# A change to a kernel

A Trainium2 kernel in raw Bass. Each change is traced through the code before it is run; then its result is given, and at the end why.

## The inputs

From the reference program:

~~~python
D_MODEL = 1024
BATCH = 1
SEQ = 2048
DEPTH = 1
CHUNK = 64
N_META = 16
Q_BLOCK = 128
MIX_WIDTH = D_MODEL
EPS = 1e-6
NEG = -1e30
DA_HEADS = 4
DA_WIDTH = MIX_WIDTH // 2
DA_V_DIM = DA_WIDTH // DA_HEADS
DA_HEAD_DIM = DA_V_DIM // 2
DA_QK = DA_HEADS * 2 * DA_HEAD_DIM
MLA_HEADS = 4
MLA_WIDTH = MIX_WIDTH - DA_WIDTH
MLA_V = MLA_WIDTH // MLA_HEADS
MLA_NOPE = 128
MLA_ROPE = 64
MLA_Q_RANK = D_MODEL // 4
MLA_KV_RANK = D_MODEL // 8
ROPE_THETA = 10000.0
IN_SIZES = (DA_QK, DA_QK, DA_WIDTH, MLA_Q_RANK, MLA_KV_RANK, MLA_ROPE)
IN_WIDTH = sum(IN_SIZES)
IN_SPLITS = tuple(int(s) for s in np.cumsum(IN_SIZES)[:-1])
D_FF = 4 * D_MODEL
kernel_name = "hymba_diffattn_mla_sandwich_block"
_drawn_inputs = setup_inputs
def setup_inputs(seed: int = 0) -> dict:
    key = jax.random.key(seed)
    ks = jax.random.split(key, 24)
    f32 = jnp.float32
    def nrm(k, shape, scale):
        return jax.random.normal(k, shape, f32) * scale
    def gain(k, shape):
        return 1.0 + 0.02 * jax.random.normal(k, shape, f32)
    return {
        "x": nrm(ks[0], (BATCH, SEQ, D_MODEL), 1.0),
        "meta_tokens": nrm(ks[1], (N_META, D_MODEL), 1.0),
        "g_attn_pre": gain(ks[2], (DEPTH, D_MODEL)),
        "w_in": nrm(ks[3], (DEPTH, D_MODEL, IN_WIDTH), D_MODEL ** -0.5),
        "da_lambda_q1": nrm(ks[4], (DEPTH, DA_HEAD_DIM), 0.1),
        "da_lambda_k1": nrm(ks[5], (DEPTH, DA_HEAD_DIM), 0.1),
        "da_lambda_q2": nrm(ks[6], (DEPTH, DA_HEAD_DIM), 0.1),
        "da_lambda_k2": nrm(ks[7], (DEPTH, DA_HEAD_DIM), 0.1),
        "g_da_sub": gain(ks[8], (DEPTH, DA_V_DIM)),
        "g_mla_q": gain(ks[9], (DEPTH, MLA_Q_RANK)),
        "w_mla_q_up": nrm(ks[10], (DEPTH, MLA_Q_RANK, MLA_HEADS * (MLA_NOPE + MLA_ROPE)), MLA_Q_RANK ** -0.5),
        "g_mla_kv": gain(ks[11], (DEPTH, MLA_KV_RANK)),
        "w_mla_kv_up": nrm(ks[12], (DEPTH, MLA_KV_RANK, MLA_HEADS * (MLA_NOPE + MLA_V)), MLA_KV_RANK ** -0.5),
        "w_o": nrm(ks[13], (DEPTH, MIX_WIDTH, D_MODEL), MIX_WIDTH ** -0.5),
        "g_attn_post": gain(ks[14], (DEPTH, D_MODEL)),
        "g_mlp_pre": gain(ks[15], (DEPTH, D_MODEL)),
        "w_ff1": nrm(ks[16], (DEPTH, D_MODEL, D_FF), D_MODEL ** -0.5),
        "w_ff2": nrm(ks[17], (DEPTH, D_FF, D_MODEL), D_FF ** -0.5),
        "g_mlp_post": gain(ks[18], (DEPTH, D_MODEL)),
    }
def setup_inputs(seed=0):
    import zlib
    import numpy as np
    out = dict(_drawn_inputs(seed))
    spreads = {}
    factors = {'g_da_sub': 26.389,
     'g_mla_q': 8.0,
     'g_mla_kv': 8.0,
     'g_attn_post': 10.396,
     'g_mlp_pre': 38.593,
     'g_mlp_post': 62.882,
     'da_lambda_k1': 4.626,
     'da_lambda_q2': 4.882}
    for name, (base, spread) in spreads.items():
        noise = np.random.default_rng([zlib.crc32(name.encode()), seed]).standard_normal(out[name].shape)
        drawn = base * np.exp(spread * noise) if base else spread * noise
        out[name] = __import__('jax').numpy.asarray(drawn.astype(out[name].dtype))
    for name, factor in factors.items():
        out[name] = (out[name] * factor).astype(out[name].dtype)
    return out
~~~

## The kernel

This version passes the check below. Parts that the changes do not touch are left out, as marked.

~~~python
import math
from contextlib import ExitStack
import numpy as np
import concourse.bass as bass
from concourse import mybir
F32 = mybir.dt.float32
F32R = mybir.dt.float32r
ALU = mybir.AluOpType
ACT = mybir.ActivationFunctionType
AX = mybir.AxisListType
P = 128
D = 1024
# ... lines 13 to 16 left out
NT = SEQ // P
KD = D // P
# ... lines 19 to 21 left out
DA_H, DA_HD, DA_V = 4, 64, 128
MLA_H, NOPE, ROPE, MLA_V = 4, 128, 64, 128
# ... lines 24 to 32 left out
LP = 2176
# ... lines 34 to 37 left out
ds = bass.ds
def f32(ap):
    return ap.bitcast(F32)
# ... lines 41 to 45 left out
def aligned(nc, ctx, name, shape, dt=F32, side="left"):
    n = math.prod(shape[1:])
    tile = ctx.enter_context(nc.sbuf_tensor(name, [shape[0], n + -n % (P if n >= P else 32)], dt, side=side))[:, 0:n]
    names = ["a", "b", "c", "d"][:len(shape) - 1]
    return tile if len(names) == 1 else tile.rearrange(f"p ({' '.join(names)}) -> p {' '.join(names)}", **dict(zip(names, shape[1:])))
class Memory:
    def __init__(self, nc, ctx, used):
        self.nc, self.ctx, self.used, self.sems = nc, ctx, used, []
# ... lines 54 to 56 left out
    def sb(self, name, shape, dt=F32):
        return aligned(self.nc, self.ctx, name, shape, dt)
    def ps(self, name, cols=512):
        return self.ctx.enter_context(self.nc.psum_tensor(name, [P, cols], F32))
    def sem(self, name):
        self.sems.append(self.nc.alloc_semaphore(name))
        return self.sems[-1]
# ... lines 64 to 71 left out
        self.w_hi, self.w_lo = (mem.sb(f"w_{s}", [P, 2, KD * P], F32R) for s in ("hi", "lo"))
        self.o_hi, self.o_lo = (mem.sb(f"o_{s}", [P, L], F32R) for s in ("hi", "lo"))
# ... lines 74 to 76 left out
        for sem in self.stored:
            engine.wait_ge(sem, 32 * 2 * DA_W // P)
def in_proj(nc, io, scr, u_hi, u_lo, ident, g_col, eps, cv_w, up, shared):
    NM, NQ, FIRST, STEP = 2 * DA_W // P, len(EVEN_CHUNKS), 2, 2
# ... lines 81 to 85 left out
        mem = Memory(nc, ctx, io.used)
# ... lines 87 to 95 left out
        ps = [mem.ps(f"qk_ps{q}") for q in range(NQ - 1)] + [pt[0][:, 0:512]]
        const_loaded, eps_ready = mem.sem("ni_const_loaded"), mem.sem("ni_eps_ready")
# ... lines 98 to 103 left out
        sums_ready, hi_ready, lo_ready = (mem.sem(f"qk_{s}_ready") for s in ("sums", "hi", "lo"))
# ... lines 105 to 117 left out
                def load(n):
                    if n >= NX:
                        sp.wait_ge(xn_ready, n - NX + 1)
                    r0, rows = TILES[n]
                    sp.dma_start(xt[0:rows, n % NX, :], io.meta if n == 0 else io.x[0, r0 - META:r0 - META + rows, :]).then_inc(x_loaded[n % NX], 16)
# ... lines 123 to 194 left out
                def split(m, u):
                    act.wait_ge(w_gained, m + 1)
                    if not (isinstance(m, int) and m < FIRST):
                        act.wait_ge(sums_ready, NQ * FIRST - 1 if isinstance(m, int) and m == FIRST else NQ * (m - 1))
                    act.activation(weights(w_hi, u), w_raw[:, u], ACT.Copy).then_inc(w_hi_ready, 1)
# ... lines 200 to 254 left out
                def split(m, u):
                    dve.wait_ge(w_hi_ready, m + 1)
                    dve.tensor_tensor(weights(w_lo, u), w_raw[:, u], f32(weights(w_hi, u)), ALU.subtract).then_inc(w_lo_ready, 1)
# ... lines 258 to 302 left out
                def sums(bank, u, c0, n):
                    for k in range(KD):
                        for i, (w, a) in enumerate(((w_hi, u_hi), (w_hi, u_lo), (w_lo, u_hi))):
                            t = pe.matmul(bank[:, 0:n], weights(w, u)[:, k], a[:, k, c0:c0 + n],
                                          start=(k == 0 and i == 0), stop=(k == KD - 1 and i == 2))
                    t.then_inc(sums_ready, 1)
                def product(m, u):
                    pe.wait_ge(w_lo_ready, m + 1)
                    for q, (c0, n) in enumerate(EVEN_CHUNKS):
                        if isinstance(m, int) and m == FIRST:
                            pe.wait_ge(lo_ready, NQ * FIRST - (1 if q == 0 else 0))
                        else:
                            pe.wait_ge(lo_ready, NQ * (m - 1) + q + 1)
                        sums(ps[q], u, c0, n)
# ... lines 317 to 343 left out
        mem = Memory(nc, ctx, io.used)
# ... lines 345 to 355 left out
        ps = [mem.ps(f"cv_ps{i}") for i in range(2)]
# ... lines 357 to 360 left out
        sums_ready, ssq_ready, root_ready, rstd_ready = (mem.sem(f"cv_{s}_ready") for s in ("sums", "ssq", "root", "rstd"))
# ... lines 362 to 411 left out
                def split(g):
                    if g >= NP:
                        act.wait_ge(w_gained, 1)
                        if g < 2 * NP - 1:
                            act.wait_ge(w_read, g - NP + 1)
                        else:
                            act.wait_ge(sums_ready, N)
                    q = g % NP
                    act.activation(quarter_of(w_hi, q), cv_w[:, q * KP:(q + 1) * KP], ACT.Copy).then_inc(w_hi_ready, 1)
# ... lines 421 to 462 left out
                def split(g):
                    q = g % NP
                    dve.wait_ge(w_hi_ready, g + 1)
                    dve.tensor_tensor(quarter_of(w_lo, q), cv_w[:, q * KP:(q + 1) * KP], f32(quarter_of(w_hi, q)),
                                      ALU.subtract).then_inc(w_lo_ready, 1)
# ... lines 468 to 545 left out
    sb = lambda name, shape: aligned(nc, ctx, f"up_{name}", shape, side="right")
# ... lines 547 to 557 left out
        src = io.w_q_up[0, k * P:(k + 1) * P, :].rearrange("p (h n) -> p h n", h=MLA_H)
        to = up.q_raw[:, k]
        swapped = to[:, NQF + NR:WQ].rearrange("p (h n) -> p h n", h=MLA_H)
        for dst, part in ((to[:, 0:NQF].rearrange("p (h n) -> p h n", h=MLA_H), src[:, :, 0:NOPE]),
                          (to[:, NQF:NQF + NR].rearrange("p (h n) -> p h n", h=MLA_H), src[:, :, NOPE:NOPE + ROPE]),
                          (swapped[:, :, 0:HALF], src[:, :, NOPE + HALF:NOPE + ROPE]),
                          (swapped[:, :, HALF:ROPE], src[:, :, NOPE:NOPE + HALF])):
# ... lines 565 to 567 left out
        src = io.w_kv_up[0].rearrange("p (h n) -> p h n", h=MLA_H)
        for part in range(2):
# ... lines 570 to 572 left out
def mla_up(nc, io, scr, ident, up, ahead):
    KQ = QR // P
    NPC = SEQ // 512
    with ExitStack() as ctx:
        mem = Memory(nc, ctx, io.used)
# ... lines 578 to 591 left out
        NB = 8
        ps = [mem.ps(f"mu_ps{i}") for i in range(NB)]
# ... lines 594 to 597 left out
        sums_ready, rot_ready, fold_hi_ready = (mem.sem(f"mu_{s}_ready") for s in ("sums", "rot", "fold_hi"))
# ... lines 599 to 610 left out
        WO_AT = {jobs.index(("rope", piece, 0)): piece - 1 for piece in (1, 2)}
        takers, taken_by, outs = [], [], []
        bank, first_banks = 0, []
# ... lines 614 to 780 left out
    sb = lambda name, shape, dt: aligned(nc, ctx, f"ahead_{name}", shape, dt)
# ... lines 782 to 796 left out
    for j, src in enumerate((scr.qk_hi, scr.qk_lo)):
# ... lines 798 to 804 left out
    for j, src in enumerate((scr.qk_hi, scr.qk_lo)):
# ... lines 806 to 818 left out
        self.o_out = right(ctx, "o_out", [P, 2, 512])
# ... lines 820 to 824 left out
def attention(nc, io, scr, ident, ahead, latent):
    H = DA_H
# ... lines 827 to 829 left out
    with ExitStack() as ctx:
        mem = Memory(nc, ctx, io.used)
# ... lines 832 to 837 left out
        second, o_out = latent.second, latent.o_out
        NPT = 8
        NTB = 3
# ... lines 841 to 850 left out
        ps_t = [mem.ps(f"da_ps_t{i}") for i in range(NTB)]
# ... lines 852 to 940 left out
            return [("product" if t < tiles_of(g) else "out", b, g) + ((t,) if t < tiles_of(g) else ())
                    for b, g in groups for t in range(tiles_of(g) + 1)]
# ... lines 943 to 967 left out
        with nc.Block() as block:
# ... lines 969 to 1139 left out
            def _(pe):
# ... lines 1141 to 1167 left out
                def product(h, g, t, **at):
                    n, rows_of = kt_base[g] + t, key_cols(t)[1]
                    pe.wait_ge(copied, NKT * h + n + 1)
                    if t == 0:
                        pe.wait_ge(v_loaded[0], 32 * (h + 1))
                        if not (isinstance(h, int) and h == 0 and g == 0):
                            pe.wait_ge(o_copied, NG * h + g)
                    elif t % 4 == 1 and t > 1:
                        pe.wait_ge(v_loaded[t // 4], 16 * (h + 1))
                    c0 = P * first_tile(g, t)
                    pe.matmul(ps_o[:, c0:512], v_meta[:, :] if t == 0 else v[:, t - 1], pT[0:rows_of, n % NPT, c0:512],
                              start=t == 0, stop=t == tiles_of(g) - 1).then_inc(pv_done, 1)
                heads(pe, {"chunk": scores, "turn": turn, "product": product})
class MixStart:
    W_AHEAD, W_IN_WALK = 4, 2
    def __init__(self, nc, mem, ctx, wide, latent):
        right = lambda name, shape, dt=F32: aligned(nc, ctx, name, shape, dt, side="right")
        self.v_raw = right("ml_v_raw", [P, NT + 1, P])
        self.qs, self.o_out = latent.qs, latent.o_out
# ... lines 1187 to 1193 stand in the diff
        self.w_gained, self.w_hi_ready, self.w_lo_ready = (mem.sem(f"mo_{s}") for s in ("w_gained", "w_hi_ready", "w_lo_ready"))
        self.sq_ready, self.mean_ready, self.log_ready, self.rstd_ready, self.normed = (
            mem.sem(f"mo_y_{s}") for s in ("sq", "mean", "log", "rstd", "normed"))
# ... lines 1197 to 1203 left out
def latent_attention(nc, io, scr, ident, work, ahead, mix):
    H = MLA_H
    NG = NT // 4
    scale = MLA_SCALE
    with ExitStack() as ctx:
        mem = Memory(nc, ctx, io.used)
        keys, rope_keys = ahead.keys[:, 0::2, :], ahead.keys[:, 1::2, :]
        qs, v_raw, o_out = mix.qs, mix.v_raw, mix.o_out
# ... lines 1212 to 1217 left out
        NTB = 3
# ... lines 1219 to 1221 left out
        sq, y_rstd, ones = bias[:, 0:512], bias[:, 512:1024], bias[:, 1024:1024 + P]
# ... lines 1223 to 1230 left out
        ps_t = [mem.ps(f"ml_ps_t{i}") for i in range(NTB)]
# ... lines 1232 to 1309 left out
            return [("product" if t < tiles_of(g) else "out", b, g) + ((t,) if t < tiles_of(g) else ())
                    for b, g in groups for t in range(tiles_of(g) + 1)]
# ... lines 1312 to 1577 left out
GROUPS = (16, 16, 8, 8, 8, 8)
FF1_GROUPS = 2
KH = KD // 2
KINDS = ("p1", "p5", "p6", "p3", "p7", "p2", "p4")
# ... lines 1582 to 1593 left out
def moving_source(io, scr, g, kind):
    if kind in SUMS:
        return scr.t[g, SUMS[kind]]
    return quarter(io, scr, g, *{"p1": (0, 0), "p2": (1, 0), "p3": (1, 1)}[kind])
class Ring:
    JOBS = {2: 1, 6: 2, 10: 3, 19: 4, 23: 5}
    def __init__(self, nc, mem):
# ... lines 1601 to 1618 stand in the diff
        return self.tile[self.slot("moving", g, kind)][:, :, :]
    def load(self, sp, source, *name):
        slot = self.slot(*name)
        sp.dma_start(self.tile[slot][:, :, :], source).then_inc(self.loaded[slot], 16)
    def wait_loaded(self, engine, *name):
        engine.wait_ge(self.loaded[self.slot(*name)], 16 * self.count[name])
# ... lines 1625 to 1627 left out
    for i, place in enumerate(((0, 0), (0, 1), (1, 1))):
# ... lines 1629 to 1631 left out
    for i, (slot, kind) in enumerate(((0, "p5"), (1, "p7"))):
# ... lines 1633 to 1639 left out
    sp.dma_start(scr.t[g, SUMS["p6"]], ring.tile[2][:, :, :]).then_inc(ring.t_stored, 16)
def store_last_sum(sp, scr, ring, g):
    sp.wait_ge(ring.t_made, ring.sums_before(g) + 4)
    sp.dma_start(scr.t[g, SUMS["p4"]], ring.tile[0][:, :, :]).then_inc(ring.t_stored, 16)
# ... lines 1644 to 1659 left out
def stationary_tiles(nc, mem):
    raw = Arrays()
    raw.tile = mem.sb("st_raw", [P, 2, 2, KD, P])
    raw.loaded = [mem.sem(f"st_raw_loaded{u}") for u in range(2)]
    return raw
def load_stationary(sp, io, scr, raw, n):
    u, g = n % 2, group_of(n)
    at = n - first_of(g)
    for r in range(2):
        if g < FF1_GROUPS:
            c0 = (2 * at + r) * P
            src = io.w_ff1.rearrange("a (k p) n -> p (a k) n", p=P)[:, :, c0:c0 + P]
        else:
            m0 = KD * (g - FF1_GROUPS)
            src = scr.hid[2 * at + r, :, m0:m0 + KD, :]
# ... lines 1675 to 1686 stand in the diff
                engine.wait_ge(sem, 16 * NT // 2)
def mix_out(nc, io, scr, work, ident, ring, raw, early, mix):
    with ExitStack() as ctx:
        mem = Memory(nc, ctx, io.used)
# ... lines 1691 to 1709 stand in the diff
        x_loaded = [mem.sem(f"mo_x_loaded{u}") for u in range(2)]
        sq_ready, mean_ready, y_log_ready, y_rstd_ready, y_normed = mix.sq_ready, mix.mean_ready, mix.log_ready, mix.rstd_ready, mix.normed
        y_hi_ready, y_lo_ready, mix_ready = mix.y_hi_ready, mix.y_lo_ready, mem.sem("mo_mix_ready")
        stat_step = mem.sem("mo_stat_step")
# ... lines 1714 to 1719 stand in the diff
            with engine.Fori(2, FIRST_SUM // 2) as j:
# ... lines 1721 to 1724 left out
        FIRST_SUM = 11
        with nc.Block() as block:
            @block.sync
            def _(sp):
                def load_x(t, u):
# ... lines 1730 to 1742 stand in the diff
                for n in range(2):
                    load_stationary(sp, io, scr, raw, n)
                def body(s, u, nth, prep, post, first):
# ... lines 1746 to 1757 left out
                    if isinstance(s, int) and s == FIRST_SUM:
                        for v in range(2):
                            sp.wait_ge(u_stored[v], 16 * len(range(v, s - 2, 2)))
                        load_first_quarters(sp, io, scr, ring, 0)
# ... lines 1762 to 1774 stand in the diff
            def _(pool):
                pool.memset(ones[:, :], 1.0 / DA_V).then_inc(const_set, 1)
# ... lines 1777 to 1787 left out
            def _(act):
                act.wait_ge(const_set, 2)
                def split_w(k):
# ... lines 1791 to 1796 stand in the diff
                    act.wait_ge(stat_step, n + 1)
                    act.activation(stat[:, u, at + 1:at + 2], stat[:, u, at:at + 1], ACT.Ln, bias=eps[:, :], scale=1.0 / D).then_inc(stat_step, 1)
                    act.wait_ge(stat_step, n + 2)
                    act.activation(stat[:, u, at + 2:at + 3], stat[:, u, at + 1:at + 2], ACT.Exp, scale=-0.5).then_inc(stat_step, 1)
                def body(s, u, nth, prep, post, first):
                    if post:
                        act.wait_ge(mix_ready, s - 1)
                        rstd(ps_m[u][:, :], s, u, 0)
                    if prep:
# ... lines 1806 to 1815 stand in the diff
                    if prep:
                        act.wait_ge(mean_ready, s + 1)
                        act.activation(y_rstd[:, :], ps_r[:, :], ACT.Ln, bias=eps[:, :]).then_inc(y_log_ready, 1)
                        act.wait_ge(y_log_ready, s + 1)
                        act.activation(y_rstd[:, :], y_rstd[:, :], ACT.Exp, scale=-0.5).then_inc(y_rstd_ready, 1)
                        act.wait_ge(y_normed, s + 1)
                        act.activation(y_hi[u], y[:, u], ACT.Copy).then_inc(y_hi_ready, 1)
# ... lines 1823 to 1834 stand in the diff
                            dve.wait_ge(h_stored[u], 16 * (nth - 1))
# ... lines 1836 to 1841 left out
                        dve.tensor_tensor(h[:, u], h[:, u], xres[:, u], ALU.add).then_inc(h_ready, 1)
                    if prep:
                        dve.wait_ge(y_rstd_ready, s + 1)
                        dve.tensor_tensor(y[:, u, 0:DA_H], y[:, u, 0:DA_H], y_rstd[:, :].rearrange("p (f t) -> p f t", f=DA_H),
# ... lines 1846 to 1865 stand in the diff
                            split_w(k)
                dve.wait_ge(const_loaded, 32)
                steps(dve, body)
            @block.tensor
            def _(pe):
                pe.wait_ge(const_set, 2)
                def product(s, u, half):
                    cols = slice(512 * half, 512 * half + 512)
                    for k in range(KD):
                        if isinstance(s, int) and s == 1 and half == 0:
                            pe.wait_ge(w_lo_ready, k + 1)
                        for i, (a, w) in enumerate(((y_hi, w_hi), (y_hi, w_lo), (y_lo, w_hi))):
# ... lines 1878 to 1883 stand in the diff
                        pe.wait_ge(y_lo_ready, s)
                        if not isinstance(s, int) or s >= 3:
                            pe.wait_ge(post_ready, s - 2)
                        product(s, u, 0)
                    if prep:
                        pe.wait_ge(sq_ready, s + 1)
# ... lines 1890 to 1895 stand in the diff
                            pe.wait_ge(u_ready, s - 2)
                        for k in range(KD):
                            m = pe.transpose(ps_t[:, k * P:(k + 1) * P], hn[:, u, k * P:(k + 1) * P], ident[:, :])
                        m.then_inc(hT_ready, 1)
                steps(pe, body)
def mlp(nc, io, scr, ring, raw, early, wide):
    NFF1 = first_of(FF1_GROUPS)
    PLAIN, SUMMED = first_of(FF1_GROUPS + 1), first_of(len(GROUPS) - 1)
# ... lines 1904 to 1913 stand in the diff
        eps = mem.sb("ff_eps", [P, 1])
        sq = mem.sb("ff_sq", [P, 2, 2, 2])
        stat = mem.sb("ff_stat", [P, 2, 3, 2])
        g_post = ring.tile[0][:, 0:2, :]
# ... lines 1918 to 1929 stand in the diff
        hid_ready = mem.sem("ff_hid_ready")
        stored, added, totalled, out_added = ({s: [mem.sem(f"ff_{what}_{s}_{u}") for u in range(2)] for s in PIECES}
                                              for what in ("stored", "added", "totalled", "out_added"))
        eps_set, gain_loaded, last_loaded = (mem.sem(f"ff_{s}") for s in ("eps_set", "gain_loaded", "last_loaded"))
# ... lines 1934 to 1959 left out
        def nth(n, first=0):
# ... lines 1961 to 1982 left out
        with nc.Block() as block:
            @block.sync
            def _(sp):
# ... lines 1986 to 2021 left out
                def middle(n):
# ... lines 2023 to 2036 left out
                    if n == SUMMED + 1:
                        sp.wait_ge(mv_lo_ready, all_made)
                        sp.dma_start(g_post, io.g_mlp_post.broadcast_to([P, D]).rearrange("p (h n) -> p h n", h=2)).then_inc(gain_loaded, 16)
                        early.wait_stored(sp, early.h_stored)
                        for name in last_sum:
                            sp.wait_ge(added[name][LAST % 2], nth(LAST - GROUPS[-1], PLAIN))
# ... lines 2043 to 2049 stand in the diff
                        store("c21", n - 1)
                    if n >= 0 and n + 2 <= LAST:
# ... lines 2052 to 2099 left out
            def _(act):
                def split(kind, n):
                    if kind in ps_sum:
                        act.wait_ge(sum_made, sum_count("p3", n))
                    else:
                        act.wait_ge(raw.loaded[n % 2], 2 * nth(n))
                    if n:
# ... lines 2107 to 2113 stand in the diff
                def take(kind, n, tile, bank, taken, free=None):
                    act.wait_ge(product_done, done(kind, n))
# ... lines 2116 to 2146 left out
                    act.activation(stat[:, u, 2, r0:r1], stat[:, u, 1, r0:r1], ACT.Exp, scale=-0.5).then_inc(rstd_ready, 1)
                act.wait_ge(eps_set, 1)
# ... lines 2149 to 2162 stand in the diff
                        moving("p2", 0)
                        split("p2", 0)
# ... lines 2165 to 2199 left out
            def _(dve):
                def made_sums(n):
                    u = n % 2
                    dve.wait_ge(raw.loaded[u], 2 * nth(n))
                    if n:
                        dve.wait_ge(st_lo_ready, split_count("p7", n - 1))
                    a11, a12, a21, a22 = (raw.tile[:, u, r, KH * h:KH * h + KH] for r in range(2) for h in range(2))
                    to = {k: stationary(k, u) for k in ps_sum}
                    dve.tensor_tensor(to["p5"], a21, a22, ALU.add).then_inc(sum_made, 1)
                    dve.tensor_tensor(to["p7"], a11, a21, ALU.subtract).then_inc(sum_made, 1)
                    dve.wait_ge(sum_made, sum_count("p5", n))
                    dve.tensor_tensor(to["p6"], to["p5"], a11, ALU.subtract).then_inc(sum_made, 1)
                    dve.wait_ge(sum_made, sum_count("p6", n))
                    dve.tensor_tensor(to["p3"], a12, to["p6"], ALU.subtract).then_inc(sum_made, 1)
                def split(kind, n):
                    dve.wait_ge(st_hi_ready, split_count(kind, n))
                    dve.tensor_tensor(st_lo[kind][:, :, :], stationary(kind, n % 2), f32(st_hi[kind][:, :, :]),
                                      ALU.subtract).then_inc(st_lo_ready, 1)
                def moving(kind, g):
                    dve.wait_ge(mv_hi_ready, moving_count(kind, g))
                    dve.tensor_tensor(mv_lo[kind][:, :, :], ring.of(g, kind), f32(mv_hi[kind][:, :, :]),
                                      ALU.subtract).then_inc(mv_lo_ready, 1)
# ... lines 2222 to 2231 left out
                def add(name, n, a, b, ready):
# ... lines 2233 to 2249 left out
                def put(row):
                    for i in range(2 * row, 2 * row + 2):
                        name = LAST_ORDER[i]
                        dve.wait_ge(normed, NFIN * (LAST - SUMMED) + i + 1)
                        dve.tensor_tensor(piece[name][LAST % 2], piece[name][LAST % 2], last_h[name], ALU.add).then_inc(last_put, 1)
# ... lines 2255 to 2262 stand in the diff
                        made_sums(n + 1)
                    then("p1", n)
# ... lines 2265 to 2314 left out
            def _(pe):
                def product(kind, n, bank, start, stop):
                    pe.wait_ge(st_lo_ready, split_count(kind, n))
                    if n == first_of(group_of(n)):
                        pe.wait_ge(mv_lo_ready, moving_count(kind, group_of(n)))
                    for k in range(KH):
                        for i, (w, a) in enumerate(((st_hi, mv_hi), (st_hi, mv_lo), (st_lo, mv_hi))):
                            m = pe.matmul(bank[:, :], w[kind][:, k], a[kind][:, k], start=start and k == 0 and i == 0,
                                          stop=stop and k == KH - 1 and i == 2, skip_group_check=True)
                    m.then_inc(product_done, 1)
                def last_of_x(n):
                    pe.wait_ge(u3_taken, n + 1)
                    product("p4", n, ps_x[n % 2], False, True)
                for n in range(LAST + 1):
# ... lines 2329 to 2339 stand in the diff
                    product("p3", n, ps_w, False, True)
# ... lines 2341 to 2358 left out
def build(nc, ins, out):
    io, scr = Arrays(), Arrays()
    (io.x, io.meta, io.g_attn_pre, io.w_in, io.lam_q1, io.lam_k1, io.lam_q2, io.lam_k2, io.g_da_sub, io.g_mla_q,
     io.w_q_up, io.g_mla_kv, io.w_kv_up, io.w_o, io.g_attn_post, io.g_mlp_pre, io.w_ff1, io.w_ff2, io.g_mlp_post,
     io.ident, io.trig_tm, io.trig_fm, io.bias) = ins
    io.out, io.used = out, []
    (scr.qk_hi, scr.qk_lo, scr.c_hi, scr.c_lo, scr.v, scr.latent, scr.mq, scr.mqr, scr.w_vo, scr.yT, scr.u, scr.t, scr.hid,
     scr.acc) = (nc.dram_tensor(f"scr_{n}", s, F32).ap() for n, s in SCRATCH.items())
    with ExitStack() as ctx:
        mem = Memory(nc, ctx, io.used)
        ident = mem.sb("ident", [P, P])
        ctx.enter_context(nc.sbuf_tensor("right_edge", [P, 88], F32, side="right"))
        ahead_ctx = ctx.enter_context(ExitStack())
        with ExitStack() as up_ctx:
            up = up_weights(nc, mem, up_ctx)
            with ExitStack() as in_ctx:
                early = Memory(nc, in_ctx, io.used)
                u_hi, u_lo = (early.sb(f"u_{s}", [P, KD, LP], F32R)[:, :, U0:LP] for s in ("hi", "lo"))
# ... lines 2377 to 2382 left out
            wide = mem.sb("wide", [P, 4, LP], F32R)
            ahead = tiles_ahead(nc, mem, ahead_ctx, wide)
            mla_up(nc, io, scr, ident, up, ahead)
        with ExitStack() as mix_ctx:
# ... lines 2387 to 2391 left out
            work = aligned(nc, mix_ctx, "work", [P, DA_H, D], side="right")
            mix = MixStart(nc, mix_mem, mix_ctx, wide, latent)
# ... lines 2394 to 2399 stand in the diff
def constants():
# ... lines 2401 to 2433 left out
~~~

## The check

Each version is built for the chip and then run in the instruction-level simulator with its race detector on. The run must end, and the outputs must be finite and agree with the reference within bounds. A version can fail by a data race, a semaphore race, a deadlock, NaN or inf, wrong values, a read of memory that it has not written, or a refusal by the build. The simulator fills memory that was never written with NaN and refuses most reads of bytes that still belong to an earlier tile.

## Change 1, to the kernel above

~~~diff
--- before.py
+++ after.py
@@ -1187,7 +1187,7 @@
         self.q_hi_ready, self.q_split = latent.q_hi_ready, latent.q_split
         self.y = self.v_raw[:, 0:2 * KD].rearrange("p (u k) t -> p u k t", u=2)
         first = self.qs[:, :, :, :].rearrange("p a b n -> p (a b n)")
-        self.y_hi, self.y_lo = (first[:, D * i:D * i + D].rearrange("p (k t) -> p k t", k=KD) for i in range(2))
+        self.y_hi, self.y_lo, self.y_hi_second = (first[:, D * i:D * i + D].rearrange("p (k t) -> p k t", k=KD) for i in range(3))
         self.w_hi, self.w_lo = ([wide[:, k, D * i:D * i + D] for k in range(self.W_AHEAD)] for i in range(2))
         self.y_loaded = [mem.sem(f"mo_y_loaded{u}") for u in range(2)]
         self.w_loaded = [mem.sem(f"mo_w_loaded{v}") for v in range(4)]
@@ -1601,18 +1601,19 @@
         self.tile = [mem.sb(f"ring{i}", [P, KH, 512]) for i in range(3)]
         self.loaded = [mem.sem(f"ring_loaded{i}") for i in range(3)]
         self.t_made, self.t_stored = mem.sem("ring_t_made"), mem.sem("ring_t_stored")
-        order = [("sum", 0), ("moving", 0, 0, 3), ("moving", 0, 3, 7)]
-        order += [("sum", g) for n, g in self.JOBS.items() if n < GROUPS[0]] + [("moving", 1, 0, 7)]
+        order = [("sum", 0), ("moving", 0)]
+        order += [("sum", g) for n, g in self.JOBS.items() if n < GROUPS[0]] + [("moving", 1)]
         order += [("sum", g) for n, g in self.JOBS.items() if n > GROUPS[0]]
-        order += [("moving", g, 0, 7) for g in range(FF1_GROUPS, len(GROUPS))]
+        order += [("moving", g) for g in range(FF1_GROUPS, len(GROUPS))]
         self.count, loads = {}, [0, 0, 0]
-        for what, g, *part in order:
-            names = [("sum", g, i) for i in range(4)] if what == "sum" else [("moving", g, KINDS[i]) for i in range(*part)]
+        for what, g in order:
+            names = ([("sum", g, i) for i in range(4)] if what == "sum" else
+                     [("moving", g, kind) for kind in (KINDS if g else ("p3", "p2", "p4"))])
             for name in names:
                 slot = self.slot(*name)
                 loads[slot] += 1
                 self.count[name] = loads[slot]
-        self.sum_order = [g for what, g, *_ in order if what == "sum"]
+        self.sum_order = [g for what, g in order if what == "sum"]
     def slot(self, what, g, name):
         return (0, 1, 2, 0)[name] if what == "sum" else (len(KINDS) * g + KINDS.index(name)) % 3
     def of(self, g, kind):
@@ -1675,12 +1676,25 @@
         sp.dma_start(raw.tile[:, u, r], src).then_inc(raw.loaded[u], 16)
 class First:
     def __init__(self, nc, mem):
-        self.mv_hi, self.mv_lo = (mem.sb(f"ff_mv_{s}_p1", [P, KH, 512], F32R) for s in ("hi", "lo"))
-        self.st_hi, self.st_lo = (mem.sb(f"ff_st_{s}_p1", [P, KH, P], F32R) for s in ("hi", "lo"))
-        self.mv_hi_ready, self.mv_lo_ready, self.st_hi_ready, self.st_lo_ready = (
-            mem.sem(f"ff_{s}_ready") for s in ("mv_hi", "mv_lo", "st_hi", "st_lo"))
+        self.mv_hi, self.mv_lo, self.st_hi, self.st_lo = {}, {}, {}, {}
+        for k in KINDS[:2]:
+            self.mv_hi[k], self.mv_lo[k] = (mem.sb(f"ff_mv_{s}_{k}", [P, KH, 512], F32R) for s in ("hi", "lo"))
+            self.st_hi[k], self.st_lo[k] = (mem.sb(f"ff_st_{s}_{k}", [P, KH, P], F32R) for s in ("hi", "lo"))
+        self.mv_hi_ready, self.mv_lo_ready, self.st_hi_ready, self.st_lo_ready, self.sum_made, self.product_done = (
+            mem.sem(f"ff_{s}") for s in ("mv_hi_ready", "mv_lo_ready", "st_hi_ready", "st_lo_ready", "sum_made", "product_done"))
         self.pieces = mem.sb("ff_pieces", [P, 8 * 512])
         self.h_stored, self.u_stored = ([mem.sem(f"ff_{s}_stored{u}") for u in range(2)] for s in ("h", "u"))
+        self.ps_x = mem.ps("ff_ps_x0")
+        self.ps_r = mem.ps("ff_ps_r")
+        self.ps_m = [mem.ps(f"ff_ps_m{i}", D) for i in range(2)]
+    def more_stationary(self, nc, ctx):
+        for k in KINDS[2:4]:
+            self.st_hi[k], self.st_lo[k] = (aligned(nc, ctx, f"ff_st_{s}_{k}", [P, KH, P], F32R) for s in ("hi", "lo"))
+    def more_moving(self, wide):
+        for i, k in enumerate(KINDS[2:4]):
+            self.mv_hi[k], self.mv_lo[k] = (wide[:, 2 * i + j, 0:4 * 512].rearrange("p (k n) -> p k n", k=KH) for j in range(2))
+    def sums(self):
+        return {"p5": self.ps_r[:, :], "p6": self.ps_m[0][:, 512:D], "p7": self.ps_m[1][:, 0:512], "p3": self.ps_m[1][:, 512:D]}
     def wait_stored(self, engine, *which):
         for sems in which:
             for sem in sems:
@@ -1691,19 +1705,17 @@
         xres, hn = work[:, 0:2], work[:, 2:4]
         w_hi, w_lo = (had + [rest[:, k] for k in range(KD - len(had))] for had, rest in
                       ((had, mem.sb(f"mo_w_{s}", [P, KD - len(had), D], F32R)) for s, had in (("hi", mix.w_hi), ("lo", mix.w_lo))))
-        ones = mem.sb("mo_ones", [P, P])
-        g_post = mem.sb("mo_g_post", [P, D])
+        ones = mix.v_raw[:, 2 * KD]
+        g_post = mix.o_out[:, :, :].rearrange("p a n -> p (a n)")
         y = mix.y
-        y_hi, y_lo = ([had, mem.sb(f"mo_y_{s}", [P, KD, P], F32R)[:, :, :]] for s, had in (("hi", mix.y_hi), ("lo", mix.y_lo)))
-        sq = mem.sb("mo_sq", [P, DA_H * P])
-        y_rstd = mem.sb("mo_y_rstd", [P, DA_H * P])
+        y_hi, y_lo = [mix.y_hi, mix.y_hi_second], [mix.y_lo, mem.sb("mo_y_lo", [P, KD, P], F32R)[:, :, :]]
+        sq = y_rstd = early.pieces[:, 3 * D:3 * D + DA_H * P]
         h = early.pieces[:, 0:2 * D].rearrange("p (u n) -> p u n", u=2)
         eps = mem.sb("mo_eps", [P, 1])
         g_pre = mem.sb("mo_g_pre", [P, KD])
-        u_out = early.pieces[:, 2 * D:4 * D].rearrange("p (u k t) -> p u k t", u=2, k=KD)
+        u_out = early.pieces[:, 2 * D:3 * D].rearrange("p (k t) -> p k t", k=KD)
         stat = mem.sb("mo_stat", [P, 2, 6])
-        ps_r = mem.ps("mo_ps_r")
-        ps_m = [mem.ps(f"mo_ps_m{i}", D) for i in range(2)]
+        ps_r, ps_m = early.ps_r, early.ps_m
         ps_t = mem.ps("mo_ps_t", D)
         const_loaded, const_set = mem.sem("mo_const_loaded"), mem.sem("mo_const_set")
         w_loaded, w_hi_ready, w_lo_ready, y_loaded = mix.w_loaded, mix.w_hi_ready, mix.w_lo_ready, mix.y_loaded
@@ -1714,6 +1726,7 @@
         post_ready, h_ready, hn_ready, hT_ready = (mem.sem(f"mo_{s}_ready") for s in ("post", "h", "hn", "hT"))
         u_ready = mem.sem("mo_u_ready")
         h_stored, u_stored = early.h_stored, early.u_stored
+        sums = {k: bank.rearrange("p (k c) -> p k c", k=KH) for k, bank in early.sums().items()}
         def steps(engine, body):
             for s in range(4):
                 body(s, s % 2, s // 2, s >= 1, s >= 2, True)
@@ -1730,13 +1743,13 @@
                     sp.dma_start(xres[:, u], flat(io.x[:, ds(t * P, P), :])).then_inc(x_loaded[u], 16)
                 def store_u(t, u):
                     hold(sp, u_ready, t + 1)
-                    sp.dma_start(scr.u[:, :, ds(t * P, P)], u_out[:, u]).then_inc(u_stored[u], 16)
-                sp.dma_start(g_post[:, :], io.g_attn_post.broadcast_to([P, D])).then_inc(const_loaded, 16)
+                    sp.dma_start(scr.u[:, :, ds(t * P, P)], u_out).then_inc(u_stored[u], 16)
                 sp.dma_start(g_pre[:, :], io.g_mlp_pre).then_inc(const_loaded, 16)
                 for k in range(4 + mix.W_IN_WALK, KD):
                     load_mix_w(sp, scr, work, mix, k)
                 for sem in mix.o_stored:
                     sp.wait_ge(sem, 16 * 2 * MLA_H)
+                sp.dma_start(g_post, io.g_attn_post.broadcast_to([P, D])).then_inc(const_loaded, 16)
                 for t in range(2):
                     sp.wait_ge(w_lo_ready, t + 5)
                     load_x(t, t)
@@ -1762,13 +1775,13 @@
                     if isinstance(s, int) and s == FIRST_SUM + 2:
                         store_first_sums(sp, scr, ring, 0)
                     if isinstance(s, int) and s == FIRST_SUM + 3:
+                        sp.wait_ge(early.mv_lo_ready, 2)
                         load_last_quarter(sp, io, scr, ring, 0)
                     if isinstance(s, int) and s == FIRST_SUM + 4:
                         store_last_sum(sp, scr, ring, 0)
                     if isinstance(s, int) and s == NT:
                         sp.wait_ge(ring.t_stored, 16 * 4)
-                        for kind in KINDS[:3]:
-                            ring.load(sp, moving_source(io, scr, 0, kind), "moving", 0, kind)
+                        ring.load(sp, moving_source(io, scr, 0, "p3"), "moving", 0, "p3")
                 steps(sp, body)
                 store_u(NT - 1, (NT - 1) % 2)
             @block.gpsimd
@@ -1791,6 +1804,10 @@
                     if k >= 4:
                         act.wait_ge(w_loaded[k % 4], 16)
                     act.activation(w_hi[k], work[:, k % 4], ACT.Copy).then_inc(w_hi_ready, 1)
+                def split_moving(kind, src):
+                    act.activation(early.mv_hi[kind][:, :, :], src, ACT.Copy).then_inc(early.mv_hi_ready, 1)
+                def split_stationary(kind, src):
+                    act.activation(early.st_hi[kind][:, :, :], src, ACT.Copy).then_inc(early.st_hi_ready, 1)
                 def rstd(src, s, u, at):
                     n = 6 * (s - 2) + at
                     act.activation(hn[:, u], src, ACT.Square, accum_out=stat[:, u, at:at + 1]).then_inc(stat_step, 1)
@@ -1806,10 +1823,10 @@
                         act.wait_ge(y_loaded[u], 16 * nth + 16)
                         act.activation(sq[:, :].rearrange("p (f t) -> p f t", f=DA_H), y[:, u, 0:DA_H], ACT.Square).then_inc(sq_ready, 1)
                     if isinstance(s, int) and s == NT + 1:
-                        ring.wait_loaded(act, "moving", 0, "p1")
-                        act.activation(early.mv_hi[:, :, :], ring.of(0, "p1"), ACT.Copy).then_inc(early.mv_hi_ready, 1)
-                        act.wait_ge(raw.loaded[0], 32)
-                        act.activation(early.st_hi[:, :, :], raw.tile[:, 0, 0, 0:KH], ACT.Copy).then_inc(early.st_hi_ready, 1)
+                        act.wait_ge(ring.t_made, 3)
+                        split_moving("p6", ring.tile[2][:, :, :])
+                        act.wait_ge(early.sum_made, 2)
+                        split_stationary("p6", sums["p6"])
                     if post:
                         act.wait_ge(h_ready, s - 1)
                         rstd(h[:, u], s, u, 3)
@@ -1823,12 +1840,36 @@
                     if isinstance(s, int) and s == 0:
                         for k in range(mix.W_AHEAD, KD):
                             split_w(k)
+                    if isinstance(s, int) and s == FIRST_SUM + 1:
+                        ring.wait_loaded(act, "sum", 0, 0)
+                        split_moving("p1", ring.tile[0][:, :, :])
+                        act.wait_ge(raw.loaded[0], 32)
+                        split_stationary("p1", raw.tile[:, 0, 0, 0:KH])
+                    if isinstance(s, int) and s == FIRST_SUM + 2:
+                        act.wait_ge(ring.t_made, 1)
+                        split_moving("p5", ring.tile[0][:, :, :])
+                    if isinstance(s, int) and s == NT:
+                        act.wait_ge(early.sum_made, 1)
+                        split_stationary("p5", sums["p5"])
+                    if isinstance(s, int) and s == NT + 1:
+                        ring.wait_loaded(act, "moving", 0, "p3")
+                        split_moving("p3", ring.tile[0][:, :, :])
+                        act.wait_ge(early.sum_made, 4)
+                        split_stationary("p3", sums["p3"])
                 steps(act, body)
             @block.vector
             def _(dve):
                 def split_w(k):
                     dve.wait_ge(w_hi_ready, k + 1)
                     dve.tensor_tensor(w_lo[k], work[:, k % 4], f32(w_hi[k]), ALU.subtract).then_inc(w_lo_ready, 1)
+                def split_moving(kind, src):
+                    dve.wait_ge(early.mv_hi_ready, KINDS.index(kind) + 1)
+                    dve.tensor_tensor(early.mv_lo[kind][:, :, :], src, f32(early.mv_hi[kind][:, :, :]),
+                                      ALU.subtract).then_inc(early.mv_lo_ready, 1)
+                def split_stationary(kind, src):
+                    dve.wait_ge(early.st_hi_ready, KINDS.index(kind) + 1)
+                    dve.tensor_tensor(early.st_lo[kind][:, :, :], src, f32(early.st_hi[kind][:, :, :]),
+                                      ALU.subtract).then_inc(early.st_lo_ready, 1)
                 def body(s, u, nth, prep, post, first):
                     if post:
                         if not first:
@@ -1846,20 +1887,30 @@
                                           ALU.mult).then_inc(y_normed, 1)
                         dve.wait_ge(y_hi_ready, s + 1)
                         dve.tensor_tensor(y_lo[u], y[:, u], f32(y_hi[u]), ALU.subtract).then_inc(y_lo_ready, 1)
+                    if isinstance(s, int) and s == FIRST_SUM + 1:
+                        split_moving("p1", ring.tile[0][:, :, :])
+                        split_stationary("p1", raw.tile[:, 0, 0, 0:KH])
                     if isinstance(s, int) and s > FIRST_SUM and s <= FIRST_SUM + 4:
                         make_sum(dve, ring, 0, s - FIRST_SUM - 1)
+                    if isinstance(s, int) and s == FIRST_SUM + 2:
+                        split_moving("p5", ring.tile[0][:, :, :])
+                    a11, a12, a21, a22 = (raw.tile[:, 0, r, KH * i:KH * i + KH] for r in range(2) for i in range(2))
+                    if isinstance(s, int) and s == NT:
+                        dve.wait_ge(raw.loaded[0], 32)
+                        dve.tensor_tensor(sums["p5"], a21, a22, ALU.add).then_inc(early.sum_made, 1)
+                        dve.wait_ge(early.sum_made, 1)
+                        dve.tensor_tensor(sums["p6"], sums["p5"], a11, ALU.subtract).then_inc(early.sum_made, 1)
+                        split_stationary("p5", sums["p5"])
                     if isinstance(s, int) and s == NT + 1:
-                        dve.wait_ge(early.mv_hi_ready, 1)
-                        dve.tensor_tensor(early.mv_lo[:, :, :], ring.of(0, "p1"), f32(early.mv_hi[:, :, :]),
-                                          ALU.subtract).then_inc(early.mv_lo_ready, 1)
-                        dve.wait_ge(early.st_hi_ready, 1)
-                        dve.tensor_tensor(early.st_lo[:, :, :], raw.tile[:, 0, 0, 0:KH], f32(early.st_hi[:, :, :]),
-                                          ALU.subtract).then_inc(early.st_lo_ready, 1)
+                        split_moving("p6", ring.tile[2][:, :, :])
+                        split_stationary("p6", sums["p6"])
+                        dve.tensor_tensor(sums["p7"], a11, a21, ALU.subtract).then_inc(early.sum_made, 1)
+                        dve.tensor_tensor(sums["p3"], a12, sums["p6"], ALU.subtract).then_inc(early.sum_made, 1)
                     if post:
                         dve.wait_ge(hT_ready, s - 1)
-                        if not first:
-                            dve.wait_ge(u_stored[u], 16 * (nth - 1))
-                        dve.tensor_tensor(u_out[:, u], ps_t[:, :].rearrange("p (k t) -> p k t", k=KD),
+                        if not (isinstance(s, int) and s == 2):
+                            dve.wait_ge(u_stored[1 - u], 16 * (nth - 1 + u))
+                        dve.tensor_tensor(u_out, ps_t[:, :].rearrange("p (k t) -> p k t", k=KD),
                                           g_pre[:, :].unsqueeze(2).broadcast_to([P, KD, P]), ALU.mult).then_inc(u_ready, 1)
                     if isinstance(s, int) and s == 0:
                         for k in range(mix.W_AHEAD, KD):
@@ -1878,6 +1929,14 @@
                             m = pe.matmul(ps_m[1 - u][:, cols], a[1 - u][:, k], w[k][:, cols],
                                           start=k == 0 and i == 0, stop=k == KD - 1 and i == 2)
                     return m
+                def first_product(kind, bank):
+                    pe.wait_ge(early.mv_lo_ready, KINDS.index(kind) + 1)
+                    pe.wait_ge(early.st_lo_ready, KINDS.index(kind) + 1)
+                    for k in range(KH):
+                        for i, (w, a) in enumerate(((early.st_hi, early.mv_hi), (early.st_hi, early.mv_lo), (early.st_lo, early.mv_hi))):
+                            m = pe.matmul(bank, w[kind][:, k], a[kind][:, k], start=k == 0 and i == 0, stop=k == KH - 1 and i == 2,
+                                          skip_group_check=True)
+                    m.then_inc(early.product_done, 1)
                 def body(s, u, nth, prep, post, first):
                     has_product = not isinstance(s, int) or 1 <= s <= NT
                     if has_product:
@@ -1890,6 +1949,10 @@
                         pe.matmul(ps_r[:, :], ones[:, :], sq[:, :], start=True, stop=True).then_inc(mean_ready, 1)
                     if has_product:
                         product(s, u, 1).then_inc(mix_ready, 1)
+                    if isinstance(s, int) and s == NT + 1:
+                        first_product("p1", early.ps_x[:, :])
+                        pe.wait_ge(post_ready, NT - 1)
+                        first_product("p5", ps_m[0][:, 0:512])
                     if post:
                         pe.wait_ge(hn_ready, s - 1)
                         if not (isinstance(s, int) and s == 2):
@@ -1904,10 +1967,10 @@
     LAST = first_of(len(GROUPS)) - 1
     with ExitStack() as ctx:
         mem = Memory(nc, ctx, io.used)
-        mv_hi, mv_lo, st_hi, st_lo = ({"p1": t} for t in (early.mv_hi, early.mv_lo, early.st_hi, early.st_lo))
-        for i, k in enumerate(KINDS[1:]):
-            mv_hi[k], mv_lo[k] = (wide[:, 2 * i + j, 0:4 * 512].rearrange("p (k n) -> p k n", k=KH) if i < 2 else
-                                  mem.sb(f"ff_mv_{s}_{k}", [P, KH, 512], F32R) for j, s in enumerate(("hi", "lo")))
+        mv_hi, mv_lo, st_hi, st_lo = early.mv_hi, early.mv_lo, early.st_hi, early.st_lo
+        early.more_stationary(nc, ctx)
+        for k in KINDS[4:]:
+            mv_hi[k], mv_lo[k] = (mem.sb(f"ff_mv_{s}_{k}", [P, KH, 512], F32R) for s in ("hi", "lo"))
             st_hi[k], st_lo[k] = (mem.sb(f"ff_st_{s}_{k}", [P, KH, P], F32R) for s in ("hi", "lo"))
         s1, s5, u2, u3 = (mem.sb(f"ff_{s}", [P, 512]) for s in ("s1", "s5", "u2", "u3"))
         piece = {s: [early.pieces[:, 1024 * i + 512 * u:1024 * i + 512 * u + 512] for u in range(2)] for i, s in enumerate(PIECES)}
@@ -1918,12 +1981,12 @@
         junk = ring.tile[1]
         last_sum = {"c11": ring.tile[0][:, 2, :], "c21": ring.tile[0][:, 3, :]}
         last_h = {name: ring.tile[2][:, i, :] for i, name in enumerate(PIECES)}
-        ps_x = [mem.ps(f"ff_ps_x{u}") for u in range(2)]
-        ps_w, ps_z = mem.ps("ff_ps_w"), mem.ps("ff_ps_z")
-        ps_sum = {k: mem.ps(f"ff_ps_sum_{k}") for k in ("p5", "p6", "p7", "p3")}
-        st_hi_ready, st_lo_ready, sum_made = early.st_hi_ready, early.st_lo_ready, mem.sem("ff_sum_made")
+        ps_x = [early.ps_x, mem.ps("ff_ps_x1")]
+        ps_w, ps_z = early.ps_m[0][:, 0:512], mem.ps("ff_ps_z")
+        ps_sum = early.sums()
+        st_hi_ready, st_lo_ready, sum_made = early.st_hi_ready, early.st_lo_ready, early.sum_made
         mv_hi_ready, mv_lo_ready = early.mv_hi_ready, early.mv_lo_ready
-        product_done = mem.sem("ff_product_done")
+        product_done = early.product_done
         s1_taken, s5_taken, u2_taken, u3_taken, c21_taken = (mem.sem(f"ff_{s}_taken") for s in ("s1", "s5", "u2", "u3", "c21"))
         c11_made, c12_made, c22_made = (mem.sem(f"ff_{s}_made") for s in ("c11", "c12", "c22"))
         last_total, last_put, last_stored = (mem.sem(f"ff_last_{s}") for s in ("total", "put", "stored"))
@@ -2043,7 +2106,7 @@
                             sp.dma_start(last_sum[name], piece_place(scr.acc, name, LAST)).then_inc(last_loaded, 16)
                         for name in PIECES:
                             sp.dma_start(last_h[name], piece_place(io.out[0], name, LAST)).then_inc(last_loaded, 16)
-                for kind in KINDS[3:]:
+                for kind in ("p2", "p4"):
                     load_moving(0, kind)
                 for n in range(PLAIN + 1):
                     if n:
@@ -2107,7 +2170,10 @@
                         act.wait_ge(product_done, done(kind, n - 1))
                     act.activation(st_hi[kind][:, :, :], stationary(kind, n % 2), ACT.Copy).then_inc(st_hi_ready, 1)
                 def moving(kind, g):
-                    ring.wait_loaded(act, "moving", g, kind)
+                    if (kind, g) == ("p7", 0):
+                        act.wait_ge(ring.t_made, 2)
+                    else:
+                        ring.wait_loaded(act, "moving", g, kind)
                     if g:
                         act.wait_ge(product_done, done(kind, first_of(g) - 1))
                     act.activation(mv_hi[kind][:, :, :], ring.of(g, kind), ACT.Copy).then_inc(mv_hi_ready, 1)
@@ -2149,14 +2215,8 @@
                 for n in range(LAST + 1):
                     u = n % 2
                     if n == 0:
-                        moving("p5", 0)
-                        split("p5", 0)
                         take("p1", 0, s1[:, :], ps_x[0], s1_taken)
-                        moving("p6", 0)
-                        split("p6", 0)
                         take("p5", 0, s5[:, :], ps_w, s5_taken)
-                        moving("p3", 0)
-                        split("p3", 0)
                         moving("p7", 0)
                         split("p7", 0)
                         take("p6", 0, u2[:, :], ps_x[0], u2_taken)
@@ -2255,8 +2315,7 @@
                 for n in range(LAST + 1):
                     u = n % 2
                     if n == 0:
-                        made_sums(0)
-                        for kind in KINDS[1:6]:
+                        for kind in KINDS[3:6]:
                             moving(kind, 0)
                             split(kind, 0)
                     if n < LAST:
@@ -2329,11 +2388,11 @@
                     x = ps_x[n % 2]
                     if n >= 2:
                         pe.wait_ge(c21_taken, n - 1)
-                    product("p1", n, x, True, True)
                     if n:
+                        product("p1", n, x, True, True)
                         last_of_x(n - 1)
                         pe.wait_ge(c12_made, n)
-                    product("p5", n, ps_w, True, True)
+                        product("p5", n, ps_w, True, True)
                     pe.wait_ge(s1_taken, n + 1)
                     product("p6", n, x, False, True)
                     pe.wait_ge(s5_taken, n + 1)
@@ -2394,6 +2453,9 @@
             latent_attention(nc, io, scr, ident, work, ahead, mix)
             ahead_ctx.close()
             ring, raw, early = Ring(nc, mem), stationary_tiles(nc, mem), First(nc, mem)
+            early.more_moving(wide)
+            with ExitStack() as place:
+                early.more_stationary(nc, place)
             mix_out(nc, io, scr, work, ident, ring, raw, early, mix)
         mlp(nc, io, scr, ring, raw, early, wide)
     clear_used(nc, io.used)
~~~

### Trace

1. Hunks in order.
- `MixStart`: a third 1024-column view of `qs`, `y_hi_second`.
- `Ring`: group 0 now counts only loads of p3, p2 and p4.
- `First`: takes p1 and p5 tiles, `sum_made`, `product_done`, PSUM `ps_x`, `ps_r`, `ps_m`; adds `more_stationary`, `more_moving`, `sums`.
- `mix_out` buffers: `ones` in `v_raw`, `g_post` in `o_out`, `sq = y_rstd`, one `u_out`.
- `mix_out` SP: `g_post` loads later; new wait on `mv_lo_ready`; only p3 is loaded at NT.
- `mix_out` ACT, DVE, PE: splits of p1, p5, p6, p3, four sums, products p1 and p5.
- `mlp`: the matching work for n = 0 goes; banks come from `early`.
- `build`: `more_moving(wide)`, and `more_stationary` in a scope closed before `mix_out`.

2. PSUM. `mix_out`: `ps_x` 1, `ps_r` 1, `ps_m` 2 x 2, `ps_t` 2, total 8 banks. `mlp`: the six early banks, `ps_x1` and `ps_z`, again 8. The Trainium skill's PSUM page gives 8 banks of 512 fp32, so both fit exactly.

3. Sums in used banks (NT = 16). p5 goes to `ps_r` at s = 16. Its last mix reader is the ACT `Ln` at s = 15; DVE passed `y_rstd_ready` 16 in that step. p6 goes to `ps_m[0][:, 512:]` at s = 16: PE writes `ps_m[1 - u]`, bank pair 1, in that step, and the post reads of pair 0 come earlier on ACT and DVE. p7 and p3 go to pair 1 at s = 17, after the post part of that step. PE's p5 product writes `ps_m[0][:, 0:512]` after `post_ready` 15, the post of s = 16. No overwrite is early.

4. Is there a bank conflict on p5? After `sum_made` 1, ACT copies `sums["p5"]` while DVE computes p6 from it: two reads of one bank. On hardware the skill's PSUM page counts simultaneous reads as a collision. The retained `made_sums` and ACT `split` read `ps_sum["p5"]` in the same overlap, in a version that passes this check. That shows the detector's treatment of it, not silicon safety; it gives no new failure here. Each new DVE sum has at most one PSUM input and writes fp32, which is legal.

5. Counts. `mv_hi_ready` rises for p1 (s = 12), p5 (13), p6 and p3 (17), values 1 to 4, matching `KINDS.index(kind) + 1`. `st_hi_ready` rises for p1 (12), p5 (16), p6 and p3 (17), again 1 to 4. DVE takes p1, p5, p6 in `mix_out` and p3 as the first of `KINDS[3:6]` in `mlp`, so the LO counts keep the order. `sum_made` ends at 4; p6 and p7 swap order, but p3 waits for 4 and `mlp` starts with all four made. `product_done` is 2 after p1 and p5, the order PE uses later.

6. Ring tile 0. p1 is the loaded quarter at s = 12; DVE splits it before `make_sum` 0 overwrites it, and ACT has finished because DVE waited on `mv_hi_ready` 1. p5 is in tile 0 after `t_made` 1. The last quarter overwrites it only after `mv_lo_ready` 2. p6 is tile 2 after `t_made` 3; p7 has index 4, slot 1, the tile `store_first_sums` pairs with p7. p3 has slot 0 and is loaded after `t_stored` 64, so count 3 on slot 0 (two sum loads, then this one) agrees. The guards inside `load_moving` are left out.

7. Do the waits close a circle? SP at s = 14 needs DVE's p5 split at s = 13; that needs ACT's end of s = 13, which needs `h_ready`, produced earlier in DVE's same step. DVE at s = 17 waits for ACT's p6 splits; ACT by then needs only `mix_ready` 16, `t_made` 3 and `sum_made` 2, all earlier. PE's p1 and p5 products at s = 17 need LO counts 1 and 2, finished by s = 16. No circle in the printed lines.

8. Single `u_out`. DVE at s writes tile s - 2 and must wait for tile s - 3. s = 3: u = 1, nth = 1, wait `u_stored[0]` 16, tile 0. s = 4: u = 0, nth = 2, wait `u_stored[1]` 16, tile 1. s = 17: nth = 8, `u_stored[0]` 128, even tiles to 14. All exact. SP's sum waits at 13 to 15 are met by `make_sum` calls that stand before DVE's `u_out` wait.

9. `sq = y_rstd`. ACT writes squares, PE reads them, `mean_ready` frees them, ACT writes the root over them, DVE reads it and raises `y_normed`, which ACT passes before the next square. It lies at 3D to 3D + 512; `u_out` ends at 3D. `ones` is row 16 of `v_raw`, while `y` takes rows 0 to 15.

10. `g_post` in `o_out`. It loads after the `o_stored` waits. DVE blocks on `const_loaded` 32 before its splits of k = 4 to 7; before `g_post` on SP stand, besides the `g_pre` load and the `o_stored` waits, only the loads of k = 6 and 7, whose source slots are 2 and 3, used by the four weights split ahead. The `w_lo_ready` 5 wait comes after `g_post`. It does not lock.

11. The reused stationary place. Four tiles of 4 x 128 x 4 = 2048 bytes, 8 KiB, are taken and released; `mo_w_hi` (16 KiB) then starts there. ACT writes p6 there at s = 17. Can PE still be reading the weights? ACT passed `mix_ready` 16, raised by the last half of the last product, so no. DVE's LO write follows `st_hi_ready`. The `wide` views for p6 and p3 replace `w_hi[0..3]` and `w_lo[0..3]` behind the same wait.

12. Who writes these bytes before `mlp` reads them? `early.more_stationary(nc, ctx)` is the first allocation of `mlp`, with the same names, shapes and order. The left side then stands as it did after `First`, if `mix_mem` (lines left out) takes nothing there. Final writes to p6 and the HI of p3 were made through the earlier handles at the same addresses, so the bytes are finite and right. Whether ownership is judged by handle rather than by the last write is not shown; this is the main residual risk.

13. Space in `mix_out`: early adds 20 KiB, while 12.5 KiB of `mo_` tiles go. The total cannot be formed, nor the width of `qs`, which must reach 3072 columns; its definition is left out.

14. Forecast: the printed orderings hold. The riskiest access is the p6 write over `mo_w_hi`, closed by `act.wait_ge(mix_ready, s - 1)`, with the later read through the reallocated name as the leftover doubt. A pass is expected.

Verdict before the run: it passes the check (chance of passing: 64 in 100).

### Result

The version was refused by the build.

~~~text
ValueError: Tensor name 'ff_st_hi_p6' already used (TensorDebugInfo(tensor_name='ff_st_hi_p6', format='NC', shape=VecI64([128, 512])))
  line 1971, in mlp: early.more_stationary(nc, ctx)
  line 1692, in more_stationary: self.st_hi[k], self.st_lo[k] = (aligned(nc, ctx, f"ff_st_{s}_{k}", [P, KH, P], F32R) for s in ("hi", "lo"))
  line 1692, in <genexpr>: self.st_hi[k], self.st_lo[k] = (aligned(nc, ctx, f"ff_st_{s}_{k}", [P, KH, P], F32R) for s in ("hi", "lo"))
  line 48, in aligned: tile = ctx.enter_context(nc.sbuf_tensor(name, [shape[0], n + -n % (P if n >= P else 32)], dt, side=side))[:, 0:n]
~~~

## Trying a fix

The message says that a tensor named `ff_st_hi_p6` already exists when `mlp` reaches line 1971, `early.more_stationary(nc, ctx)`. The change calls this method twice. `build` calls it first with `place`, and `aligned` creates `ff_st_hi_p6` and its three companions there. Closing `place` returns their 8 KiB but not their names. Line 1692 in `mlp` then forms the same name again, and the build refuses it. Step 12 noticed equal names but asked only who owns the bytes. A repair has to hold the space in `mlp` under unused names. Renaming the second set would be enough for the message, but `mlp` would then read through handles other than the ones that `mix_out` wrote through. Keeping the handles in `early` and reserving their place with four unused tiles avoids that question.

~~~diff
--- before.py
+++ after.py
@@ -1969,5 +1969,7 @@
         mem = Memory(nc, ctx, io.used)
         mv_hi, mv_lo, st_hi, st_lo = early.mv_hi, early.mv_lo, early.st_hi, early.st_lo
-        early.more_stationary(nc, ctx)
+        for k in KINDS[2:4]:
+            for s in ("hi", "lo"):
+                mem.sb(f"ff_place_{s}_{k}", [P, KH, P], F32R)
         for k in KINDS[4:]:
             mv_hi[k], mv_lo[k] = (mem.sb(f"ff_mv_{s}_{k}", [P, KH, 512], F32R) for s in ("hi", "lo"))
~~~

The four `ff_place_` names occur nowhere else in print, and their shapes and order match the released tiles, so they should cover the same 8 KiB before any other tile of `mlp`. Writes and reads of p6 and p3 now share one handle. The risks are a left-side tile in the left-out part of `mix_mem`, which would shift the place, a checker that objects to released handles, and a total or ordering fault that the refusal hid. A pass remains more likely than not. Chance of passing: 73 in 100.

The patched version failed with a data race.

~~~text
PsumBankConflict: PSUM bank conflict (core 0): Activation READ(ff_ps_r) and the earlier DVE READ(ff_ps_r) both use PSUM bank 1, partitions 0-31, and nothing orders them: the earlier instruction is DVE instruction #2164 and engine Activation is only synchronized with DVE instructions through #2163. Two engines may not access one 2048-byte PSUM bank within the same 32-partition quadrant at the same time, reads included and whether or not their bytes overlap (here partitions 0-127 on DVE and 0-127 on Activation): the bank is one single-ported RAM per partition and the hardware does not arbitrate. On trn2 the NEFF runs to completion and NRT reports TRAINIUM_NC_ERROR_TYPE_PSUM_COLLISION (NRT_EXEC_COMPLETED_WITH_ERR, code 1004), a colliding read can return corrupted data and a colliding Activation or DVE write is mostly dropped; measured for every pairing of a PE write, an Activation read or write and a DVE read or write in one block, clean across quadrants and across banks. Order the two with a semaphore wait, or put them on different banks. (neuron-cc's scheduler fences such pairs, in a 
~~~

### A second try, on top of the first

The first fault is gone: the build accepts the names, and the run reached one that the refusal had hidden. Bank 1 is `ff_ps_r`, which holds the p5 sum. At s = 16 DVE writes it, and `sum_made` becomes 1. DVE then reads it to form p6, while ACT, released by `act.wait_ge(early.sum_made, 1)`, reads it to split p5. ACT knows DVE only through #2163, which fits the p5 sum; #2164 fits the p6 subtraction. Step 4 saw this pair but excused it by `made_sums`. There ACT waits for `sum_count("p3", n)`, after every sum, so no overlap existed. ACT has to wait for the p6 sum too, count 2. The other printed ACT reads wait for 2 or 4, after DVE's reads of their banks. The message is cut after "in a".

~~~diff
--- before.py
+++ after.py
@@ -1850,5 +1850,5 @@
                         split_moving("p5", ring.tile[0][:, :, :])
                     if isinstance(s, int) and s == NT:
-                        act.wait_ge(early.sum_made, 1)
+                        act.wait_ge(early.sum_made, 2)
                         split_stationary("p5", sums["p5"])
                     if isinstance(s, int) and s == NT + 1:
~~~

Count 2 is raised when the p6 subtraction ends, so ACT's read of `ff_ps_r` follows DVE's. DVE reads that bank again only after `st_hi_ready` 2, which ACT raises. No circle arises, because both sums stand before `split_stationary("p5", ...)` on DVE and need nothing from this ACT split. At s = 17 the p6 reads are ordered by `st_hi_ready` 3, and p3 waits for 4. Left-out ring guards and the reused place in `mlp` are still unproved by the run. Chance of passing: 73 in 100.

The patched version passed the check.

The pass confirms both patches together: the build accepts the names and the checker finds p5's reads ordered. The address match, which leans on the left-out `mix_mem` lines, was not tested alone, and nothing was run on a chip. The patch cures both faults and gives up only the overlap of ACT's p5 copy with DVE's p6 subtraction. "after DVE's reads of their banks" is false for p6 and p3: DVE reads p6 later, behind `st_hi_ready` 3, and p3 later still, in `mlp`'s `split`, behind `st_hi_ready` again.

## Why change 1 failed

A tensor name stays taken after the scope that allocated it has closed. The message reports only that the name is already used; that the first scope had closed by then is read from `build`, where `place` ends before `mlp` is called. Before the change, each of these p6 and p3 tiles was allocated once, in `mlp`.

The second rule is that two engines may not access one PSUM bank within the same quadrant at the same time, reads included, so an order must stand between them. Before the change, ACT's `split` in `mlp` waited for all four sums. This failure did not depend on that second fault.

On a chip. The build refuses this version, so no program exists and nothing reaches a chip.

The trace in hindsight. Step 12 went wrong. It saw that `early.more_stationary(nc, ctx)` allocates "with the same names, shapes and order" and took this as reassurance about addresses. It assumed without checking that a name may be registered twice once its scope has closed. The printed code gives a hint: names are made distinct by prefixes such as `ml_`, `mo_` and `ff_`, and `more_stationary` is the function that the diff calls twice with fixed names. That a used name is refused is shown only by the message. Step 14 repeated the doubt as one of ownership and forecast a pass. Its sentence "the printed orderings hold" is also false, because nothing ordered the two reads of the p5 bank.

Step 4 found the two overlapping reads of the p5 bank and closed them by a false comparison with the passing code, where p3 is the last sum that `made_sums` makes and ACT waits for it. That code does not have the overlap and shows nothing about the detector's treatment of it. The first try's run showed that the checker objects, and the patched version, in which ACT waits for `early.sum_made` 2, passed.

To carry over. When a change calls an allocating helper a second time, check that the tensor names it forms differ on each call, because closing the scope of the first allocation frees its space and not its name.
